# A change to a kernel

A Trainium2 kernel in raw Bass. Each change is traced through the code before it is run; then its result is given, and at the end why.

## The inputs

From the reference program:

~~~python
D_MODEL = 1024
BATCH = 1
SEQ = 512
DEPTH = 1
N_META = 16
ATT_HEADS = 8
ATT_KV_HEADS = 2
ATT_HEAD_DIM = 64
ATT_REP = ATT_HEADS // ATT_KV_HEADS
WINDOW = 128
BLOCK = 128
GLA_HEADS = 4
GLA_DK = 64
GLA_DV = 128
GLA_RANK = 16
GLA_TAU = 16.0
GLA_CHUNK = 64
N_DIR = 2
ATT_WIDTH = ATT_HEADS * ATT_HEAD_DIM
ATT_KV_WIDTH = ATT_KV_HEADS * ATT_HEAD_DIM
GLA_QK_WIDTH = GLA_HEADS * GLA_DK
GLA_WIDTH = GLA_HEADS * GLA_DV
MIX_WIDTH = ATT_WIDTH + GLA_WIDTH
PROJ_WIDTHS = (ATT_WIDTH, ATT_KV_WIDTH, ATT_KV_WIDTH, GLA_QK_WIDTH, GLA_QK_WIDTH, GLA_WIDTH, GLA_WIDTH, N_DIR * GLA_RANK)
IN_WIDTH = sum(PROJ_WIDTHS)
SPLIT_POINTS = tuple(int(v) for v in np.cumsum(PROJ_WIDTHS)[:-1])
D_FF = 2816
LN_EPS = 1e-5
DN_ALPHA = (2.0 * DEPTH) ** 0.25
DN_BETA = (8.0 * DEPTH) ** -0.25
kernel_name = "hymba_swa_gla_macaron_deepnorm_encoder"
_drawn_inputs = setup_inputs
def setup_inputs(seed: int = 0) -> dict:
    key = jax.random.key(seed)
    ks = jax.random.split(key, 24)
    nrm = jax.random.normal
    f32 = jnp.float32
    def gain(k, shape):
        return 1.0 + 0.02 * nrm(k, shape, f32)
    def small(k, shape, s=0.02):
        return s * nrm(k, shape, f32)
    return {
        'x': nrm(ks[0], (BATCH, SEQ, D_MODEL), f32),
        'meta_tokens': nrm(ks[1], (N_META, D_MODEL), f32),
        'ln_in_g': gain(ks[2], (D_MODEL,)),
        'ln_in_b': small(ks[3], (D_MODEL,)),
        'ffn1_ln_g': gain(ks[4], (DEPTH, D_MODEL)),
        'ffn1_ln_b': small(ks[5], (DEPTH, D_MODEL)),
        'ffn1_w_gate': nrm(ks[6], (DEPTH, D_MODEL, D_FF), f32) * D_MODEL ** -0.5,
        'ffn1_w_up': nrm(ks[7], (DEPTH, D_MODEL, D_FF), f32) * D_MODEL ** -0.5,
        'ffn1_w_down': nrm(ks[8], (DEPTH, D_FF, D_MODEL), f32) * (D_FF ** -0.5 * DN_BETA),
        'w_in': nrm(ks[9], (DEPTH, D_MODEL, IN_WIDTH), f32) * D_MODEL ** -0.5,
        'attn_sink': small(ks[10], (DEPTH, ATT_HEADS), 0.5),
        'gla_gate_w2': nrm(ks[11], (DEPTH, N_DIR, GLA_RANK, GLA_QK_WIDTH), f32) * GLA_RANK ** -0.5,
        'gla_gate_b': small(ks[12], (DEPTH, N_DIR, GLA_QK_WIDTH), 0.1),
        'gla_norm_g': gain(ks[13], (DEPTH, GLA_DV)),
        'w_out': nrm(ks[14], (DEPTH, MIX_WIDTH, D_MODEL), f32) * (MIX_WIDTH ** -0.5 * DN_BETA),
        'mix_ln_g': gain(ks[15], (DEPTH, D_MODEL)),
        'mix_ln_b': small(ks[16], (DEPTH, D_MODEL)),
        'ffn2_w_gate': nrm(ks[17], (DEPTH, D_MODEL, D_FF), f32) * D_MODEL ** -0.5,
        'ffn2_w_up': nrm(ks[18], (DEPTH, D_MODEL, D_FF), f32) * D_MODEL ** -0.5,
        'ffn2_w_down': nrm(ks[19], (DEPTH, D_FF, D_MODEL), f32) * (D_FF ** -0.5 * DN_BETA),
        'ffn2_ln_g': gain(ks[20], (DEPTH, D_MODEL)),
        'ffn2_ln_b': small(ks[21], (DEPTH, D_MODEL)),
    }
def setup_inputs(seed=0):
    import zlib
    import numpy as np
    out = dict(_drawn_inputs(seed))
    spreads = {}
    factors = {'attn_sink': 25.626,
     'gla_gate_b': 6.229,
     'gla_norm_g': 23.912,
     'mix_ln_g': 2.828,
     'mix_ln_b': 2.817,
     'ffn2_ln_g': 8.71,
     'ffn2_ln_b': 8.111}
    for name, (base, spread) in spreads.items():
        noise = np.random.default_rng([zlib.crc32(name.encode()), seed]).standard_normal(out[name].shape)
        drawn = base * np.exp(spread * noise) if base else spread * noise
        out[name] = __import__('jax').numpy.asarray(drawn.astype(out[name].dtype))
    for name, factor in factors.items():
        out[name] = (out[name] * factor).astype(out[name].dtype)
    return out
~~~

## The kernel

This version passes the check below. Parts that the changes do not touch are left out, as marked.

~~~python
from contextlib import ExitStack
import numpy as np
import concourse.bass as bass
from concourse import mybir
F32 = mybir.dt.float32
F16 = mybir.dt.float16
I32 = mybir.dt.int32
ALU = mybir.AluOpType
ACT = mybir.ActivationFunctionType
AX = mybir.AxisListType
LARGEST = bass.bass_isa.ReduceOp.max
P = 128
D_MODEL, SEQ, N_META = 1024, 512, 16
T = SEQ + N_META
HALF = T // 2
KD = D_MODEL // P
D_FF = 2816
KF = D_FF // P
# ... lines 19 to 25 left out
CH = 88
NCH = T // CH
# ... lines 28 to 32 left out
SINK_COL = N_META
KEYS = T + 1
# ... lines 35 to 45 left out
N_GU, N_DN = KF, KD
IN_COLS = [N_DIR * RANK + 2 * P] + [2 * P] * 8
N_IN, N_OUT = len(IN_COLS), KD // 2
GU = [0, N_GU + N_DN + N_IN + N_OUT]
DN = [GU[0] + N_GU, GU[1] + N_GU]
IN0 = DN[0] + N_DN
OUT0 = IN0 + N_IN
GU_COLS = 2 * KD * P
DN_COLS = KF * P
OUT_COLS = KD * 2 * P
SLOT = DN_COLS
# ... lines 57 to 61 left out
XF_GU, XF_IN, XF_INQ, XF_FOUND = [0, 2], 1, 3, 4
KF_A = KF - 2
HID, HID_B, MIX = [0, 3], [1, 4], 2
# ... lines 65 to 68 left out
HI_STEPS = [0, 2, 7]
# ... lines 70 to 75 left out
def build(nc, xT, params, rel_in, head_in, bias_meta, ident_in, masks_in, reset_in, w2_in,
          gate, up, down, w_in, w_out, out):
    with ExitStack() as ctx:
# ... lines 79 to 82 left out
        PS = ctx.enter_context(nc.psum_tensor("PS", [P, 8, 512], F32))
# ... lines 84 to 86 left out
        stage = sb("stage", [P, 2, SLOT])
        wsp = sb("wsp", [P, 2, 2, SLOT], F16)
        big = sb("big", [P, (KF + 2) * T])
        hid = big[:, :].rearrange("p (m t) -> p m t", m=KF + 2)
        hid_s = big[:, :].bitcast(F16).rearrange("p (m s t) -> p m s t", m=KF + 2, s=2)
# ... lines 92 to 99 left out
        wscale = sb("wscale", [P, 2])
# ... lines 101 to 111 left out
        hmax = sb("hmax", [P, KF])
# ... lines 113 to 134 left out
        pools = {"big": [big, 0, (KF + 2) * T], "arena": [arena, 0, 9616],
# ... lines 136 to 211 left out
        w_hi = sem("w_hi")
        w_ready = sem("w_ready")
# ... lines 214 to 218 left out
        h_max = sem("h_max")
# ... lines 220 to 287 left out
        def w_view(slot, part, kt, cols):
            return wsp[:, slot, part, 0:kt * cols].rearrange("p (k n) -> p k n", k=kt)
        Z = N_DIR * RANK
        TILES = ([("z", 0, 0, 0)] + [("g", i, i // 2, (Z if i < 2 else 0) + P * (i % 2)) for i in range(G_HEADS)]
# ... lines 292 to 295 left out
        LAST_OF = [max(n for n, t in enumerate(TILES) if t[2] == c) for c in range(N_IN)]
# ... lines 297 to 300 left out
        def unit_keys(n):
            blocks = [0] if n < 0 else [b for b in (n - 1, n, n + 1) if 0 <= b < NB]
            lo, hi = SINK_COL + 1 + BLOCK * blocks[0], SINK_COL + 1 + BLOCK * (blocks[-1] + 1)
            runs = [(0, hi)] if blocks[0] == 0 else [(0, SINK_COL + 1), (lo, hi)]
# ... lines 305 to 307 left out
        def chunk(ap, c):
            return ap[..., CH * c:CH * (c + 1)]
        def unit_cols(u):
            return sum(hi - lo for lo, hi in unit_keys(UNITS[u][0])[0])
# ... lines 312 to 322 left out
        def _(sp):
            def load_gu(f, m, slot):
                sp.dma_start(stage[:, slot, 0:KD * P], gate[f][m]).then_inc(w_loaded[slot], 16)
                sp.dma_start(stage[:, slot, KD * P:GU_COLS], up[f][m]).then_inc(w_loaded[slot], 16)
            def load_halves(src, slot, cols):
                h = cols // 2
                sp.dma_start(stage[:, slot, 0:h], src[:, 0:h]).then_inc(w_loaded[slot], 16)
                sp.dma_start(stage[:, slot, h:cols], src[:, h:cols]).then_inc(w_loaded[slot], 16)
# ... lines 331 to 333 left out
            for f in range(2):
                for m in range(2):
                    if f:
                        sp.wait_ge(w_ready, GU[f] + m - 1)
                    load_gu(f, m, (GU[f] + m) % 2)
                with sp.Fori(0, (N_GU - 2) // 2) as i:
                    for t in range(2):
                        sp.wait_ge(w_ready, GU[f] + 1 + t + 2 * i)
                        load_gu(f, 2 * i + 2 + t, (GU[f] + t) % 2)
                with sp.Fori(0, N_DN // 2) as i:
                    for t in range(2):
                        sp.wait_ge(w_ready, DN[f] - 1 + t + 2 * i)
                        load_halves(down[f][2 * i + t], (DN[f] + t) % 2, DN_COLS)
                if f == 0:
                    for n in range(N_IN):
                        sp.wait_ge(w_ready, IN0 + n - 1)
                        load_halves(w_in[n], (IN0 + n) % 2, KD * IN_COLS[n])
                    for n in range(N_OUT):
                        sp.wait_ge(w_ready, OUT0 + n - 1)
# ... lines 353 to 358 left out
        def _(pe):
# ... lines 360 to 364 left out
            def layer_norm(L):
                if L:
                    pe.wait_ge(res_done, 2 + KD * L - 1)
                for k in range(SHIFT_TILES[L], KD):
                    if k == KD - 1 and L:
                        squares(L, sq_sum[:, :], True)
                    if L:
                        pe.wait_ge(res_done, 2 + KD * (L - 1) + k + 1)
                    else:
                        pe.wait_ge(centred, k + 1)
                    for h in range(2):
                        mm = nc.tensor.matmul(PS[:, h, 0:HALF], ones[:, :], X[:, k, h * HALF:(h + 1) * HALF],
                                              start=k == SHIFT_TILES[L], stop=k == KD - 1)
                mm.then_inc(delta_ready, 1)
                if L == 0:
                    squares(L, sq_sum[:, :], True)
                pe.wait_ge(squared, KD * (L + 1))
                squares(L, tmp_b[:, 1, :], False).then_inc(sq_total, 1)
# ... lines 383 to 389 left out
            def gu_tile(c, slot, m, s, f, first=False):
                pe.wait_ge(w_ready, c + 1)
                pe.wait_ge(hid_done, KF * f + m + 1)
                for g, k in [(g, k) for k in range(KD) for g in range(2)] if first else [(g, k) for g in range(2) for k in range(KD)]:
                    for wp, xp in PRODUCTS:
                        if first and g == 0 and wp == 0:
                            pe.wait_ge((x_hi, x_ready)[xp], 2 * KD * f + k + 1)
                        w = wsp[:, slot, wp, (g * KD + k) * P:(g * KD + k + 1) * P]
# ... lines 398 to 401 left out
            def res_tile(r, s, w, src, kt, k_sem=None, k0=0, norm=None, split_at=None, before_b=None):
                pe.wait_ge(res_done, r + 1)
                for k in range(kt):
                    if norm is not None and k == 5:
                        shift_mean(norm)
                    if k == split_at:
                        mm.then_inc(res_ready, 1)
                        if before_b is not None:
                            pe.wait_ge(*before_b)
                    if k_sem is not None:
                        pe.wait_ge(k_sem, k0 + k + 1)
                    b = split_at is not None and k >= split_at
# ... lines 414 to 418 left out
                mm.then_inc(res_ready if split_at is None else res_ready_b, 1)
            def ffn(f):
                for m in range(2):
                    gu_tile(GU[f] + m, (GU[f] + m) % 2, m, m, f, first=m == 0)
                with pe.Fori(0, (N_GU - 2) // 2) as i:
                    for t in range(2):
                        gu_tile(GU[f] + 2 + t + 2 * i, (GU[f] + t) % 2, 2 * i + 2 + t, t, f)
                def down_tile(c, slot, r, s, first=False, norm=None, before_b=None):
                    pe.wait_ge(w_ready, c + 1)
                    res_tile(r, s, lambda p, k: wsp[:, slot, p, k * P:(k + 1) * P], lambda p, k: hid_s[:, k, p, :], KF,
                             hs_ready if first else None, KF * f, norm, KF_A, before_b)
                pe.wait_ge(hid_done, 2 + KF * (f + 1) - 1)
                for q in range(2):
                    down_tile(DN[f] + q, (DN[f] + q) % 2, 2 * KD * f + q, q, first=q == 0,
                              before_b=(hid_done, 2 + KF * (f + 1)))
                with pe.Fori(0, (N_DN - 4) // 2) as i:
# ... lines 435 to 440 left out
            def first_proj_tiles():
                pe.wait_ge(w_ready, IN0 + 1)
                for k in range(KD):
                    for n in range(2):
                        kind, _, c, col = TILES[n]
                        m = Z if kind == "z" else P
                        for wp, xp in PRODUCTS:
                            if n == 0 and wp == 0:
                                pe.wait_ge((x_hi, x_ready)[xp], KD + k + 1)
                            w = w_view(IN0 % 2, wp, KD, IN_COLS[c])[:, k, col:col + m]
# ... lines 451 to 455 left out
            def proj_tile(n):
                kind, i, c, col = TILES[n]
                ci = IN0 + c
                pe.wait_ge(w_ready, ci + 1)
# ... lines 460 to 471 left out
                elif kind == "av":
                    for t in range(NB + 1):
                        rows = N_META if t == 0 else BLOCK
                        lo = 0 if t == 0 else N_META + BLOCK * (t - 1)
                        dst = PS[0:rows, bank + 1, 0:P] if t == 0 else PS[:, bank, P * (t - 1):P * t]
                        mm = products(dst, (P, lo, lo + rows), True)
# ... lines 478 to 494 left out
            def gla_keys(j, n):
# ... lines 496 to 505 left out
                for s in range(2):
                    for d in range(N_DIR):
                        mm = nc.tensor.transpose(PS[0:CH, 6 + i % 2, (2 * s + d) * P:(2 * s + d + 1) * P],
                                                 chunk(k_ex[j][:, d, :], 2 * n + s), ident[:, :])
# ... lines 510 to 523 left out
            def a_scores(j, c):
# ... lines 525 to 531 left out
                for d in range(N_DIR):
                    for a in range(2):
                        rows = slice(DK * a, DK * (a + 1))
                        mm = nc.tensor.matmul(PS[0:CH, 2 * (n % 2) + a, d * CH:(d + 1) * CH],
                                              chunk(k_in[j][rows, d, :], c), chunk(q_in[j][rows, d, :], c),
                                              start=True, stop=True)
                mm.then_inc(a_ready, 1)
            def outputs(j, c):
# ... lines 540 to 545 left out
                for a in range(2):
# ... lines 547 to 551 left out
                    for d in dirs:
                        step = c if d == 0 else NCH - 1 - c
                        mm = nc.tensor.matmul(dst, state[j][rows, d, step, :], chunk(q_ex[j][rows, d, :], c),
# ... lines 555 to 592 left out
            def att_scores(u):
# ... lines 594 to 599 left out
                for g in range(GROUPS):
# ... lines 601 to 605 left out
                    else:
# ... lines 607 to 609 left out
                        for lo, hi in runs:
                            mm = nc.tensor.matmul(dst[:, col:col + hi - lo], q, kT[rows, lo:hi], start=True, stop=True)
                            col += hi - lo
                mm.then_inc(s_ready, 1)
            def att_transposes(u):
# ... lines 615 to 620 left out
                for g in range(GROUPS):
                    pe.wait_ge(diag_done, 2 * u + g + 1)
                    p = score_buf(2 * u + g)
                    for i, lo in enumerate([0] + [SINK_COL + 1 + BLOCK * b for b in range(len(blocks))]):
                        mm = nc.tensor.matmul(PS[:, 4 + g, i * P:(i + 1) * P], p[:, lo:lo + P], diag[:, u % 2, g, :],
# ... lines 626 to 646 left out
            layer_norm(0)
            ffn(0)
            layer_norm(1)
            first_proj_tiles()
            for n in range(2, len(TILES)):
                proj_tile(n)
                if n in LAST_OF:
                    for q in GATES_AFTER.get(LAST_OF.index(n), []):
# ... lines 655 to 672 left out
            for n in range(KD):
                c = OUT0 + n // 2
                pe.wait_ge(w_ready, c + 1)
                res_tile(KD + n, n % 2, lambda p, k: w_view(c % 2, p, KD, 2 * P)[:, k, P * (n % 2):P * (n % 2 + 1)],
                         lambda p, k: xs[:, p, k, :], KD, m_ready if n == 0 else None, norm=2 if n == SHIFT_TILES[2] else None)
            layer_norm(2)
            ffn(1)
            layer_norm(3)
        @block.scalar
        def _(act):
            act.dma_start(par[:, :], params).then_inc(par_loaded, 16)
            def square(L, k):
                if L and k >= SHIFT_TILES[L]:
                    act.wait_ge(res_done, 2 + KD * (L - 1) + k + 1)
                else:
                    act.wait_ge(centred, KD * L + k + 1)
# ... lines 689 to 695 stand in the diff
                act.wait_ge(delta_ready, L + 1)
                nc.scalar.activation(halves(delta), pair(0), ACT.Copy).then_inc(delta_out, 1)
                nc.scalar.activation(halves(delta_sq), pair(0), ACT.Square).then_inc(delta_out, 1)
# ... lines 699 to 704 stand in the diff
                        if L == 0 and k == 0:
                            act.wait_ge(b_step, B_STEPS)
                        nc.scalar.activation(xs[:, 0, k, :], X[:, k, :], ACT.Identity, scale=par_s[:, C_G[L] + k:C_G[L] + k + 1],
                                             bias=par_s[:, C_B[L] + k:C_B[L] + k + 1]).then_inc(x_hi, 1)
                    nc.scalar.activation(H[:, k, :], X[:, k, :], ACT.Identity, scale=par[:, C_G[L] + k:C_G[L] + k + 1],
                                         bias=par[:, C_B[L] + k:C_B[L] + k + 1]).then_inc(h_ready, 1)
            def split_hi(c, slot, cols):
                act.wait_ge(w_scale, 4 * c + 3)
                nc.scalar.activation(wsp[:, slot, 0, 0:cols], stage[:, slot, 0:cols], ACT.Copy,
                                     scale=wscale[:, slot:slot + 1]).then_inc(w_hi, 1)
            def silu_tile(c, slot, m, s, f):
                act.wait_ge(gu_ready, KF * f + m + 1)
                act.wait_ge(out_scale, c + 1)
# ... lines 718 to 728 stand in the diff
                        if m in (0, KF_A):
                            act.wait_ge(h_step, 4 * i + 3)
                            act.wait_ge(hid_done, 2 + KF * f + (KF_A if m == 0 else KF))
                        if m >= 2:
                            act.wait_ge(hs_ready, KF * f + m - 1)
                        nc.scalar.activation(hid_s[:, m, 0, :], hid[:, m + 2, :], ACT.Copy,
                                             scale=hscale[:, i:i + 1]).then_inc(hs_hi, 1)
                c = GU[f] + KF_A
                split_hi(c + 1, (c + 1) % 2, GU_COLS)
                hidden_hi(HI_STEPS[0], HI_STEPS[1])
                silu_tile(c, c % 2, KF_A, 0, f)
# ... lines 740 to 748 stand in the diff
                    if 0 < q < N_DN - 1 or q and f == 0:
                        act.wait_ge(res_ready_b, KD * f + q)
                        split_hi(c, c % 2, DN_COLS if q < N_DN - 1 else KD * IN_COLS[0])
                    if q >= SHIFT_TILES[L]:
                        for k in range(0 if q == SHIFT_TILES[L] else q, q + 1):
                            square(L, k)
            def proj_out(n):
                kind, i, c, _ = TILES[n]
                bank = 2 * (n % 2)
                slot = (IN0 + c) % 2
# ... lines 759 to 762 left out
                act.wait_ge(out_scale, IN0 + c + 1)
                if kind == "z":
                    last = out(halves(zT), pair(bank, Z))
                elif kind == "g":
                    last = out(halves(sg[:, i, :]), pair(bank), ACT.Silu)
                elif kind == "gv":
                    last = out(gv[:, i % NCH, 2 * P * (i // NCH):2 * P * (i // NCH + 1)], PS[0:CH, bank, 0:2 * P])
                elif kind == "aq":
# ... lines 771 to 774 left out
                    last = out(qT[:, i, HALF:T], PS[:, bank + 1, 0:HALF])
                elif kind == "ak":
                    out(kT[:, 0:N_META], PS[:, bank, 0:N_META])
                    out(kT[:, N_META + 1:HALF + 1], PS[:, bank, N_META:HALF])
                    last = out(kT[:, HALF + 1:KEYS], PS[:, bank + 1, 0:HALF])
                elif kind == "av":
                    out(av[:, 1:NB + 1, :], PS[:, bank, :].rearrange("p (t n) -> p t n", n=P))
                    last = out(av[0:N_META, 0, :], PS[0:N_META, bank + 1, 0:P])
                else:
                    last = out(halves({"gq": gqT, "gk": gkT}[kind][:, i, :]), pair(bank))
                last.then_inc(proj_done, 1)
# ... lines 786 to 817 left out
            def outputs_out(j, c):
                n = j * NCH + c
                act.wait_ge(o_ready, n + 1)
                nc.scalar.activation(chunk(gO[:, 2 * j:2 * j + 2, :], c), PS[:, 4:6, 0:CH], ACT.Copy).then_inc(o_done, 1)
# ... lines 822 to 865 left out
                    act.wait_ge(o_final, 2)
                for g in range(GROUPS):
                    act.wait_ge(pt_ready, 2 * u + g + 1)
                    nc.scalar.activation(PT[:, g, 0:k, j * P:(j + 1) * P],
                                         PS[:, 4 + g, 0:k * P].rearrange("p (k n) -> p k n", n=P), ACT.Copy).then_inc(pt_out, 1)
            for k in range(KD):
# ... lines 872 to 878 stand in the diff
            act.dma_start(w2[:, :, :], w2_in).then_inc(const_loaded, 16)
            act.dma_start(rel[:, :], rel_in).then_inc(const_loaded, 16)
# ... lines 881 to 889 stand in the diff
                        gates(q)
                    if TILES[n][2] in DECAYS_AT:
                        decays(0, [DECAYS_AT[TILES[n][2]]])
                proj_out(n)
                if n == LAST_QUERY:
                    for i in range(NCH // 2):
# ... lines 896 to 905 left out
                nc.scalar.activation(xs[:, 0, k, :], mix[:, k, :], ACT.Copy, scale=hscale[:, MIX:MIX + 1]).then_inc(m_hi, 1)
            for n in range(N_OUT):
                c = OUT0 + n + 1
                if n:
                    act.wait_ge(res_ready, KD + 2 * n)
                split_hi(c, c % 2, OUT_COLS if n < N_OUT - 1 else GU_COLS)
# ... lines 912 to 918 stand in the diff
        def _(dve):
            def centre(L):
                dve.wait_ge(mean_ready, L + 1)
# ... lines 922 to 932 stand in the diff
                def split_lo(k):
                    dve.wait_ge(h_ready, KD * L + k + 1)
                    nc.vector.scalar_tensor_tensor(xs[:, 1, k, :], H[:, k, :], xscale[:, L:L + 1], xs[:, 0, k, :],
                                                   ALU.mult, ALU.subtract).then_inc(x_ready, 1)
                for k in range(KD):
                    if k == 0:
                        dve.wait_ge(shifted0, L + 1)
                    else:
                        dve.wait_ge(shifted, (KD - 1) * L + k)
                    nc.vector.tensor_tensor(X[:, k, :], X[:, k, :], rstd[:, :], ALU.mult).then_inc(normed, 1)
                    if k >= 2 and L < 3:
                        split_lo(k - 2)
                if L < 3:
                    split_lo(KD - 2)
                    split_lo(KD - 1)
            def scale_of(largest, e, neg, scale, inv, signal, at):
                nc.vector.tensor_scalar(e, largest.bitcast(I32), EXP_MASK, None, ALU.bitwise_and).then_inc(signal, 1)
                dve.wait_ge(signal, at + 1)
                nc.vector.tensor_scalar(neg, e, (EXP_TOP + 1) * EXP_ONE, -1.0, ALU.max, ALU.mult).then_inc(signal, 1)
                dve.wait_ge(signal, at + 2)
                nc.vector.tensor_scalar(scale.bitcast(I32), neg, (2 * 127 + EXP_TOP) * EXP_ONE, None, ALU.add).then_inc(signal, 1)
                nc.vector.tensor_scalar(inv.bitcast(I32), neg, -1.0, -EXP_TOP * EXP_ONE, ALU.mult, ALU.add).then_inc(signal, 1)
            def hidden_max(m):
                nc.vector.tensor_reduce(hmax[:, :].unsqueeze(2)[:, m, :], hid[:, m + 2, :], AX.X, ALU.max,
                                        apply_absolute_value=True).then_inc(h_max, 1)
            def chunk_max(c, slot, half_c, cols, tile=None, tile_at=0):
                one = slice(slot, slot + 1)
                if tile is not None:
                    dve.wait_ge(hid_done, 2 + tile_at + tile + 1)
                dve.wait_ge(w_loaded[slot], 32 * half_c + 32)
                nc.vector.tensor_reduce(cmax[:, one], stage[:, slot, 0:cols], AX.X, ALU.max,
                                        apply_absolute_value=True).then_inc(w_max, 1)
                if tile is not None:
                    hidden_max(tile)
            def split(c, slot, cols, xf=None, used=None):
                chunk_scale(c, slot, xf, used)
                chunk_lo(c, slot, cols)
            def chunk_scale(c, slot, xf=None, used=None):
                one = slice(slot, slot + 1)
                dve.wait_ge(w_all, c + 1)
                scale_of(call[:, one], cexp[:, one], cneg[:, one], wscale[:, one], winv[:, one], w_scale, 4 * c)
                if used is not None:
                    dve.wait_ge(proj_done, used)
                if xf is not None:
                    out_scale_of(c, slot, xf)
            def chunk_lo(c, slot, cols):
                one = slice(slot, slot + 1)
                dve.wait_ge(w_hi, c + 1)
                nc.vector.scalar_tensor_tensor(wsp[:, slot, 1, 0:cols], stage[:, slot, 0:cols], wscale[:, one],
                                               wsp[:, slot, 0, 0:cols], ALU.mult, ALU.subtract).then_inc(w_ready, 1)
            def out_scale_of(c, slot, xf):
                dve.wait_ge(w_scale, 4 * c + 4)
                nc.vector.tensor_tensor(oscale[:, slot:slot + 1], winv[:, slot:slot + 1], xinv[:, xf:xf + 1],
                                        ALU.mult).then_inc(out_scale, 1)
            def hidden_tile(m, slot, s, f):
                dve.wait_ge(silu_ready, KF * f + m + 1)
                nc.vector.scalar_tensor_tensor(halves(hid[:, m + 2, :]), pair(4 * s + 2), oscale[:, slot:slot + 1],
                                               halves(tmp_a[:, s, :]), ALU.mult, ALU.mult).then_inc(hid_done, 1)
            def residual_tile(n, s, r, slot, r_b=None):
                dve.wait_ge(res_ready, r + 1)
                sum_a = nc.vector.scalar_tensor_tensor(halves(X[:, n, :]), pair(2 * s), oscale[:, slot:slot + 1], halves(H[:, n, :]),
                                                       ALU.mult, ALU.add)
                if r_b is None:
                    sum_a.then_inc(res_done, 1)
                else:
# ... lines 998 to 1000 left out
                    nc.vector.scalar_tensor_tensor(halves(X[:, n, :]), pair(4 + 2 * s), oscale_b[:, slot:slot + 1],
                                                   halves(X[:, n, :]), ALU.mult, ALU.add).then_inc(res_done, 1)
            def back_scale(i, share):
# ... lines 1004 to 1007 left out
                nc.vector.tensor_scalar(xinv[:, XF_FOUND + i:XF_FOUND + i + 1], hinv[:, one], share, None, ALU.mult).then_inc(xf_done, 1)
            def ffn(f):
                def step(m):
                    c = GU[f] + m
                    last = m == KF - 1
# ... lines 1013 to 1019 stand in the diff
                    nc.vector.tensor_reduce(hm[:, i:i + 1], hmax[:, first:last], AX.X, ALU.max).then_inc(h_max, 1)
                def hidden_lo(first, last):
                    for m in range(first, last):
                        i = HID[f] if m < KF_A else HID_B[f]
                        dve.wait_ge(hs_hi, KF * f + m + 1)
                        nc.vector.scalar_tensor_tensor(hid_s[:, m, 1, :], hid[:, m + 2, :], hscale[:, i:i + 1], hid_s[:, m, 0, :],
                                                       ALU.mult, ALU.subtract).then_inc(hs_ready, 1)
                step(0)
                step(1)
                with dve.Fori(0, (N_GU - 4) // 2) as i:
                    for t in range(2):
                        m, c, slot = 2 + t + 2 * i, GU[f] + 2 + t + 2 * i, (GU[f] + t) % 2
                        chunk_max(c + 1, 1 - slot, (GU[f] + t + 3) // 2 + i, GU_COLS, m - 1, KF * f)
                        split(c + 1, 1 - slot, GU_COLS, XF_GU[f])
                        hidden_tile(m, slot, t, f)
                c, f0 = GU[f] + KF_A, KF * f
                slot, other = c % 2, (c + 1) % 2
                chunk_max(c + 1, other, (c + 1) // 2, GU_COLS, KF_A - 1, f0)
                largest_hidden(HID[f], 0, KF_A, 0)
                chunk_scale(c + 1, other, XF_GU[f])
                back_scale(HID[f], 0.5 / ALPHA)
                chunk_lo(c + 1, other, GU_COLS)
                chunk_max(c + 2, slot, (c + 2) // 2, DN_COLS)
                hidden_tile(KF_A, slot, 0, f)
                chunk_scale(c + 2, slot)
                hidden_lo(LO_STEPS[0], LO_STEPS[1])
                chunk_lo(c + 2, slot, DN_COLS)
                hidden_lo(LO_STEPS[1], LO_STEPS[2])
                chunk_max(c + 3, other, (c + 3) // 2, DN_COLS, KF_A, f0)
                hidden_tile(KF_A + 1, other, 1, f)
                chunk_scale(c + 3, other)
                hidden_lo(LO_STEPS[2], LO_STEPS[3])
                dve.wait_ge(hid_done, 2 + KF * (f + 1))
                hidden_max(KF - 1)
                largest_hidden(HID_B[f], KF_A, KF, 1)
# ... lines 1055 to 1061 stand in the diff
                    out_scale_of(c, c % 2, XF_FOUND + HID[f])
                    nc.vector.tensor_tensor(oscale_b[:, c % 2:c % 2 + 1], winv[:, c % 2:c % 2 + 1],
                                            xinv[:, XF_FOUND + HID_B[f]:XF_FOUND + HID_B[f] + 1],
# ... lines 1065 to 1070 stand in the diff
                        centre(2 * f + 1)
                        dve.wait_ge(centred, KD * (2 * f + 2))
                    dve.wait_ge(out_scale, c + 1)
                    dve.wait_ge(out_scale_b, KD * f + q + 1)
                    residual_tile(q, q % 2, 2 * KD * f + q, c % 2, KD * f + q)
            def gates(q):
# ... lines 1077 to 1084 left out
                nc.vector.tensor_tensor(lg, lg, tmp_a[:, q % 2, :], ALU.subtract).then_inc(log_gate, 1)
                dve.wait_ge(log_gate, q + 1)
                nc.vector.tensor_tensor_scan(v, reset[:, :], lg, 0.0, ALU.mult, ALU.add).then_inc(scanned, 1)
                dve.wait_ge(scanned, q + 1)
                nc.vector.tensor_copy(B_end[:, q, :], v.rearrange("p (c t) -> p c t", c=NCH)[:, :, CH - 1]).then_inc(ends_done, 1)
                if d == 1:
                    dve.wait_ge(ends_done, q + 1)
                    nc.vector.tensor_tensor(v, v, lg, ALU.subtract).then_inc(decay_done, 1)
            def exponents(j, d):
# ... lines 1094 to 1100 left out
                    nc.vector.tensor_tensor(a, v, v[:, :, MID:MID + 1].to_broadcast([P, NCH, CH]),
                                            ALU.subtract).then_inc(rel_a, 1)
                    nc.vector.tensor_tensor(b, B_end[:, q, :].unsqueeze(2).to_broadcast([P, NCH, CH]), v,
                                            ALU.subtract).then_inc(rel_b, 1)
# ... lines 1105 to 1107 left out
            def decayed(j, d):
                    q = N_DIR * j + d
                    dve.wait_ge(dec_exp, 4 * q + 1)
                    nc.vector.tensor_tensor(q_in[j][:, d, :], q_in[j][:, d, :], gqT[:, j, :], ALU.mult).then_inc(dec_dve, 1)
                    dve.wait_ge(dec_exp, 4 * q + 2)
                    nc.vector.tensor_tensor(k_in[j][:, d, :], k_in[j][:, d, :], gkT[:, j, :], ALU.mult).then_inc(dec_dve, 1)
            def state_step(j, s):
# ... lines 1115 to 1118 left out
                for d in range(N_DIR):
# ... lines 1120 to 1124 left out
                    else:
                        dve.wait_ge(end_exp, q + 1)
                        nc.vector.scalar_tensor_tensor(state[j][:, d, s + 1, :], state[j][:, d, s, :], E_end[:, q, c:c + 1],
                                                       new, ALU.mult, ALU.add).then_inc(st_done, 1)
            def mask_scores(j, c):
# ... lines 1130 to 1132 left out
                nc.vector.tensor_tensor(both.rearrange("p (a d t) -> p a d t", d=2, a=2),
                                        PS[0:CH, 2 * (n % 2):2 * (n % 2) + 2, 0:2 * CH].rearrange("p a (d t) -> p a d t", d=2),
                                        masks[:, :, :].unsqueeze(1).to_broadcast([CH, 2, N_DIR, CH]),
                                        ALU.mult).then_inc(a_masked, 1)
# ... lines 1137 to 1163 left out
            def norm_step(n):
# ... lines 1165 to 1170 left out
                else:
                    dve.wait_ge(o_rstd, 4 * (h + 1))
                    dve.wait_ge(o_gated, h + 1)
                    nc.vector.scalar_tensor_tensor(o, o, par[:, C_NORM:C_NORM + 1], rms, ALU.mult, ALU.mult).then_inc(o_final, 1)
# ... lines 1175 to 1196 left out
            def att_recip(u):
# ... lines 1198 to 1203 left out
                for g in range(GROUPS):
                    i = 2 * u + g
                    dve.wait_ge(p_rec, i + 1)
                    nc.vector.tensor_scalar(diag[:, u % 2, g, :], ident[:, :], srec[:, i:i + 1], None, ALU.mult).then_inc(diag_done, 1)
# ... lines 1208 to 1220 left out
            def layer_norm_scales():
# ... lines 1222 to 1226 left out
                nc.vector.scalar_tensor_tensor(bound[:, :], gain_bias[:, :, 0], D_MODEL ** 0.5, gain_bias[:, :, 1],
                                               ALU.mult, ALU.add).then_inc(b_step, 1)
# ... lines 1229 to 1231 left out
                nc.vector.tensor_scalar(xinv[:, XF_INQ:XF_INQ + 1], xinv[:, XF_IN:XF_IN + 1], DH ** -0.5, None,
                                        ALU.mult).then_inc(b_step, 1)
                for L in range(3):
                    nc.vector.tensor_scalar(par_s[:, 16 * L:16 * L + 16], par[:, 16 * L:16 * L + 16], xscale[:, L:L + 1], None,
                                            ALU.mult).then_inc(b_step, 1)
                dve.wait_ge(b_step, B_STEPS)
            layer_norm_scales()
            dve.wait_ge(x_loaded[0], 16)
            for n in range(1, SHIFT_TILES[0]):
                add_tile(nc.vector, dve, 0, n)
            dve.wait_ge(x_loaded[1], 16)
            centre(0)
# ... lines 1244 to 1253 stand in the diff
                    chunk_max(c, c % 2, c // 2, KD * 2 * P)
                d = DECAYS_AT.get(i)
# ... lines 1256 to 1262 stand in the diff
                    dve.wait_ge(out_scale, c + 1)
                    nc.vector.tensor_tensor(qscale[:, t[1]:t[1] + 1], oscale[:, c % 2:c % 2 + 1], head[:, t[1]:t[1] + 1],
                                            ALU.mult).then_inc(q_scale, 1)
                for q in GATES_AFTER.get(i - 1, []):
                    gates(q)
                if d is not None:
# ... lines 1269 to 1287 left out
            for k in range(KD):
                dve.wait_ge(m_hi, k + 1)
                nc.vector.scalar_tensor_tensor(xs[:, 1, k, :], mix[:, k, :], hscale[:, MIX:MIX + 1], xs[:, 0, k, :],
                                               ALU.mult, ALU.subtract).then_inc(m_ready, 1)
            dve.wait_ge(xf_done, MIX + 1)
            for n in range(N_OUT):
                c = OUT0 + n
                out_scale_of(c, c % 2, XF_FOUND + MIX)
                last = n == N_OUT - 1
                cols = GU_COLS if last else OUT_COLS
                chunk_max(c + 1, (c + 1) % 2, (c + 1) // 2, cols)
                split(c + 1, (c + 1) % 2, cols, XF_GU[1] if last else None)
                if 2 * n == SHIFT_TILES[2]:
                    centre(2)
                    dve.wait_ge(centred, KD * 3)
                dve.wait_ge(out_scale, c + 1)
# ... lines 1304 to 1310 stand in the diff
        def _(pool):
            nc.gpsimd.memset(ones[:, :], 1.0 / D_MODEL).then_inc(ready0, 1)
            nc.gpsimd.memset(ones_dv[:, :], 1.0 / DV).then_inc(ready0, 1)
            nc.gpsimd.memset(eps[:, 0:1], EPS).then_inc(ready0, 1)
            nc.gpsimd.memset(eps[:, 1:2], EPS / ALPHA ** 2).then_inc(ready0, 1)
# ... lines 1316 to 1321 stand in the diff
            def add_squares(L, first, last):
                for n in range(first, last + 1):
                    pool.wait_ge(squared, KD * L + n + 1)
                    if n > 1:
                        pool.wait_ge(sq_summed, (KD - 2) * L + n - 1)
                    nc.gpsimd.tensor_tensor(sq_sum[:, :], tmp_b[:, 0, :] if n == 1 else sq_sum[:, :], tmp_b[:, n % 2, :],
                                            ALU.add).then_inc(sq_summed, 1)
            def add_tiles(L, first, last):
                for n in range(first, last + 1):
                    pool.wait_ge(res_done, 2 + KD * (L - 1) + n + 1)
                    add_tile(nc.gpsimd, pool, L, n)
            def shift_tiles(L):
                pool.wait_ge(delta_out, 2 * L + 1)
                for k in range(1, KD):
                    nc.gpsimd.tensor_tensor(X[:, k, :], X[:, k, :], delta, ALU.subtract).then_inc(shifted, 1)
            def hidden_chunks(f):
                for c in range(GU[f] + 2, DN[f]):
                    over_all(c, c % 2)
                pool.wait_ge(h_max, (KF + 2) * f + KF_A + 1)
# ... lines 1341 to 1348 stand in the diff
                    c = DN[f] + q + 1
                    if 0 < q < N_DN - 1 or q and f == 0:
                        over_all(c, c % 2)
                    if q == 1:
                        add_tiles(L, 1, 1)
                    elif 1 < q < SHIFT_TILES[L]:
# ... lines 1355 to 1358 left out
                if f == 0:
                    over_all(IN0 + 1, (IN0 + 1) % 2)
                shift_tiles(L)
            def over_all_h(i):
                nc.gpsimd.partition_all_reduce(hall[:, i:i + 1], hm[:, i:i + 1], P, LARGEST).then_inc(h_all, 1)
# ... lines 1364 to 1373 left out
            nc.gpsimd.tensor_tensor(sinks[:, :], par[:, C_SINK:C_SINK + HEADS], head[:, REP:REP + HEADS], ALU.mult).then_inc(sinks_done, 1)
            down_chunks(0)
            def decays(j, dirs=range(N_DIR)):
                for d in dirs:
                    q = N_DIR * j + d
                    pool.wait_ge(dec_exp, 4 * q + 3)
                    nc.gpsimd.tensor_tensor(q_ex[j][:, d, :], q_ex[j][:, d, :], gqT[:, j, :], ALU.mult).then_inc(dec_pool, 1)
                    pool.wait_ge(dec_exp, 4 * q + 4)
                    nc.gpsimd.tensor_tensor(k_ex[j][:, d, :], k_ex[j][:, d, :], gkT[:, j, :], ALU.mult).then_inc(dec_pool, 1)
            for i in range(N_IN):
                if i:
                    over_all(IN0 + i + 1, (IN0 + i + 1) % 2)
                if i in DECAYS_AT:
                    decays(0, [DECAYS_AT[i]])
            def gate_outputs(j):
                for h in (2 * j, 2 * j + 1):
                    pool.wait_ge(o_sq, h + 1)
                    nc.gpsimd.tensor_tensor(gO[:, h, :], gO[:, h, :], sg[:, h, :], ALU.mult).then_inc(o_gated, 1)
# ... lines 1392 to 1407 left out
            over_all_h(MIX)
# ... lines 1409 to 1414 left out
            over_all(GU[1] + 1, (GU[1] + 1) % 2)
# ... lines 1416 to 1453 left out
    cols = [v.reshape(KD, P).T for v in (ln_in_g, ln_in_b, ffn1_ln_g, ffn1_ln_b, mix_ln_g, mix_ln_b, ffn2_ln_g, ffn2_ln_b)]
# ... lines 1455 to 1494 left out
~~~

## The check

Each version is built for the chip and then run in the instruction-level simulator with its race detector on. The run must end, and the outputs must be finite and agree with the reference within bounds. A version can fail by a data race, a semaphore race, a deadlock, NaN or inf, wrong values, a read of memory that it has not written, or a refusal by the build. The simulator fills memory that was never written with NaN and refuses most reads of bytes that still belong to an earlier tile.

## Change 1, to the kernel above

~~~diff
--- before.py
+++ after.py
@@ -689,7 +689,7 @@
                 if k >= 2:
                     act.wait_ge(sq_summed, (KD - 2) * L + max(1, k - 2))
                 nc.scalar.activation(tmp_b[:, k % 2, :], X[:, k, :], ACT.Square).then_inc(squared, 1)
-            def layer_norm(L):
+            def layer_norm(L, chunk=None):
                 if L == 0:
                     act.wait_ge(par_loaded, 16)
                     act.wait_ge(ready0, 5)
@@ -699,6 +699,8 @@
                 act.wait_ge(var_ready, L + 1)
                 e = min(L, 1)
                 nc.scalar.activation(std[:, :], std[:, :], ACT.Sqrt, bias=eps[:, e:e + 1]).then_inc(std_ready, 1)
+                if chunk is not None:
+                    split_hi(*chunk)
                 for k in range(KD):
                     act.wait_ge(normed, KD * L + k + 1)
                     if L < 3:
@@ -718,11 +720,16 @@
                 nc.scalar.activation(halves(tmp_a[:, s, :]), pair(4 * s), ACT.Silu,
                                      scale=oscale[:, slot:slot + 1]).then_inc(silu_ready, 1)
             def ffn(f):
-                with act.Fori(0, (N_GU - 2) // 2) as i:
+                for m in range(2):
+                    c = GU[f] + m
+                    if m:
+                        split_hi(c + 1, (c + 1) % 2, GU_COLS)
+                    silu_tile(c, c % 2, m, m, f)
+                with act.Fori(0, (N_GU - 4) // 2) as i:
                     for t in range(2):
-                        c, slot = GU[f] + t + 2 * i, (GU[f] + t) % 2
+                        c, slot = GU[f] + 2 + t + 2 * i, (GU[f] + t) % 2
                         split_hi(c + 1, 1 - slot, GU_COLS)
-                        silu_tile(c, slot, 2 * i + t, t, f)
+                        silu_tile(c, slot, 2 * i + 2 + t, t, f)
                 def hidden_hi(first, last):
                     for m in range(first, last):
                         i = HID[f] if m < KF_A else HID_B[f]
@@ -740,9 +747,8 @@
                 split_hi(c + 2, c % 2, DN_COLS)
                 hidden_hi(HI_STEPS[1], HI_STEPS[2])
                 silu_tile(c + 1, (c + 1) % 2, KF_A + 1, 1, f)
-                hidden_hi(HI_STEPS[2], KF_A)
                 split_hi(c + 3, (c + 1) % 2, DN_COLS)
-                hidden_hi(KF_A, KF)
+                hidden_hi(HI_STEPS[2], KF)
                 L = 2 * f + 1
                 for q in range(N_DN):
                     c = DN[f] + q + 1
@@ -872,7 +878,7 @@
                 square(0, k)
                 if k == 3:
                     split_hi(0, 0, GU_COLS)
-            layer_norm(0)
+            layer_norm(0, (GU[0] + 1, 1, GU_COLS))
             act.dma_start(ident[:, :], ident_in).then_inc(const_loaded, 16)
             act.dma_start(masks[:, :, :], masks_in).then_inc(const_loaded, 16)
             act.dma_start(reset[:, :], reset_in).then_inc(const_loaded, 16)
@@ -881,9 +887,9 @@
             act.dma_start(head[:, :], head_in).then_inc(const_loaded, 16)
             act.dma_start(bias_m[:, :, :], bias_meta).then_inc(const_loaded, 16)
             ffn(0)
-            layer_norm(1)
+            layer_norm(1, (IN0 + 1, (IN0 + 1) % 2, KD * 2 * P))
             for n in range(len(TILES)):
-                if n == 0 or n - 1 in LAST_OF:
+                if n - 1 in LAST_OF:
                     c = IN0 + TILES[n][2] + 1
                     split_hi(c, c % 2, KD * 2 * P)
                     for q in GATES_AFTER.get(TILES[n][2] - 1, []):
@@ -912,7 +918,7 @@
                 if 2 * n >= SHIFT_TILES[2]:
                     for k in range(0 if 2 * n == SHIFT_TILES[2] else 2 * n, 2 * n + 2):
                         square(2, k)
-            layer_norm(2)
+            layer_norm(2, (GU[1] + 1, (GU[1] + 1) % 2, GU_COLS))
             ffn(1)
             layer_norm(3)
         @block.vector
@@ -922,11 +928,13 @@
                 for k in range(KD):
                     x = halves((X if L == 0 or k < SHIFT_TILES[L] else H)[:, k, :])
                     nc.vector.scalar_tensor_tensor(x, pair(6), -float(KD) / SHIFT_TILES[L], x, ALU.mult, ALU.add).then_inc(centred, 1)
-            def layer_norm(L):
+            def layer_norm(L, chunk=None):
                 dve.wait_ge(delta_out, 2 * L + 2)
                 dve.wait_ge(sq_total, L + 1)
                 nc.vector.tensor_tensor(halves(std[:, :]), pair(4), halves(delta_sq), ALU.subtract).then_inc(var_ready, 1)
                 nc.vector.tensor_tensor(X[:, 0, :], X[:, 0, :], delta, ALU.subtract).then_inc(shifted0, 1)
+                if chunk is not None:
+                    chunk_scale(*chunk)
                 dve.wait_ge(std_ready, L + 1)
                 nc.vector.reciprocal(rstd[:, :], std[:, :]).then_inc(rstd_ready, 1)
                 dve.wait_ge(rstd_ready, L + 1)
@@ -1013,7 +1021,9 @@
                     cols = DN_COLS if last else GU_COLS
                     if m:
                         chunk_max(c + 1, (c + 1) % 2, (c + 1) // 2, cols, m - 1, KF * f)
-                    split(c + 1, (c + 1) % 2, cols, None if last else XF_GU[f])
+                        split(c + 1, (c + 1) % 2, cols, None if last else XF_GU[f])
+                    else:
+                        chunk_lo(c + 1, (c + 1) % 2, cols)
                     hidden_tile(m, c % 2, m % 2, f)
                 def largest_hidden(i, first, last, reductions):
                     dve.wait_ge(h_max, (KF + 2) * f + last + reductions)
@@ -1055,7 +1065,6 @@
                 hidden_lo(LO_STEPS[3], KF_A)
                 back_scale(HID_B[f], 0.5 / ALPHA)
                 hidden_lo(KF_A, KF)
-                chunk_lo(c + 3, other, DN_COLS)
                 dve.wait_ge(xf_done, HID_B[f] + 1)
                 for q in range(N_DN):
                     c = DN[f] + q
@@ -1065,6 +1074,8 @@
                                             ALU.mult).then_inc(out_scale_b, 1)
                     if 0 < q < N_DN - 1 or q and f == 0:
                         cols, xf = (DN_COLS, None) if q < N_DN - 1 else (KD * IN_COLS[0], XF_IN)
+                        if q == 1:
+                            dve.wait_ge(w_ready, c + 1)
                         chunk_max(c + 1, (c + 1) % 2, (c + 1) // 2, cols)
                         split(c + 1, (c + 1) % 2, cols, xf)
                     if q == SHIFT_TILES[2 * f + 1]:
@@ -1244,10 +1255,10 @@
             chunk_max(0, 0, 0, GU_COLS)
             split(0, 0, GU_COLS, XF_GU[0])
             chunk_max(1, 1, 0, GU_COLS)
-            layer_norm(0)
+            layer_norm(0, (1, 1, XF_GU[0]))
             ffn(0)
             chunk_max(IN0 + 1, (IN0 + 1) % 2, (IN0 + 1) // 2, KD * 2 * P)
-            layer_norm(1)
+            layer_norm(1, (IN0 + 1, (IN0 + 1) % 2, XF_IN))
             for i in range(N_IN):
                 c = IN0 + i + 1
                 if i:
@@ -1256,7 +1267,10 @@
                 if d is not None:
                     exponents(0, d)
                 xf = None if i == N_IN - 1 else XF_INQ if i + 1 in (2, 6, 7) else XF_IN
-                split(c, c % 2, KD * 2 * P, xf, 2 + LAST_OF[i - 1] + 1 if i and xf is not None else None)
+                if i:
+                    split(c, c % 2, KD * 2 * P, xf, 2 + LAST_OF[i - 1] + 1 if xf is not None else None)
+                else:
+                    chunk_lo(c, c % 2, KD * 2 * P)
                 for t in [t for t in TILES if t[0] == "aq" and t[2] == i + 1]:
                     if t[1] == 0:
                         dve.wait_ge(const_loaded, 16 * N_CONST)
@@ -1304,7 +1318,7 @@
                 for t in range(2):
                     residual_tile(2 * n + t, t, KD + 2 * n + t, c % 2)
             chunk_max(GU[1] + 1, (GU[1] + 1) % 2, (GU[1] + 1) // 2, GU_COLS)
-            layer_norm(2)
+            layer_norm(2, (GU[1] + 1, (GU[1] + 1) % 2, XF_GU[1]))
             ffn(1)
             layer_norm(3)
         @block.gpsimd
@@ -1316,6 +1330,17 @@
             nc.gpsimd.memset(kT[:, SINK_COL:SINK_COL + 1], 0.0).then_inc(ready0, 1)
             for n, s in enumerate((hid_done, hid_done, res_done, res_done, proj_done, proj_done)):
                 nc.gpsimd.memset(credit[:, n:n + 1], 0.0).then_inc(s, 1)
+            def chunk_lo(c, slot, f):
+                pool.wait_ge(w_ready, c)
+                pool.wait_ge(w_hi, c + 1)
+                h = DN_COLS // 2
+                for a in (0, h):
+                    lo = nc.gpsimd.scalar_tensor_tensor(wsp[:, slot, 1, a:a + h], stage[:, slot, a:a + h], wscale[:, slot:slot + 1],
+                                                        wsp[:, slot, 0, a:a + h], ALU.mult, ALU.subtract)
+                    if a == 0:
+                        pool.wait_ge(h_max, (KF + 2) * (f + 1))
+                        over_all_h(HID_B[f])
+                lo.then_inc(w_ready, 1)
             def over_all(c, slot):
                 pool.wait_ge(w_max, c + 1)
                 nc.gpsimd.partition_all_reduce(call[:, slot:slot + 1], cmax[:, slot:slot + 1], P, LARGEST).then_inc(w_all, 1)
@@ -1341,8 +1366,7 @@
                 over_all_h(HID[f])
                 for c in (DN[f], DN[f] + 1):
                     over_all(c, c % 2)
-                pool.wait_ge(h_max, (KF + 2) * (f + 1))
-                over_all_h(HID_B[f])
+                chunk_lo(c, c % 2, f)
             def down_chunks(f):
                 L = 2 * f + 1
                 for q in range(N_DN):
~~~

### Trace

1. The diff, hunk by hunk.
- Act `layer_norm` gains `chunk` and calls `split_hi(*chunk)` after Sqrt: wsp hi, `w_hi`.
- Act `ffn`: tiles 0 and 1 are peeled, `Fori` drops to 9 trips, and the split of GU+1 goes.
- Act `ffn` tail: `split_hi(c + 3)` comes before `hidden_hi(HI_STEPS[2], KF)`.
- Act calls for L=0, 1, 2 pass chunks 1, IN0+1, GU[1]+1. The n==0 split goes.
- DVE `layer_norm` gains `chunk_scale` after `shifted0`: wscale, winv, oscale, `w_scale`, `out_scale`.
- DVE `step(0)` and projection i=0 keep only `chunk_lo`.
- DVE drops `chunk_lo(c + 3)` and at q==1 waits `w_ready >= c+1`.
- DVE calls pass the same chunks with XF_GU[0], XF_IN, XF_GU[1].
- Pool gains a `chunk_lo` of two halves with `over_all_h(HID_B[f])` between them, incrementing `w_ready`.

2. Numbers. KF=22, KF_A=20, KD=8, N_IN=9, N_OUT=4. GU=[0,43], DN=[22,65], IN0=30, OUT0=39. DN_COLS=2816, so h=1408, and the two halves cover columns 0..1408 and 1408..2816. In `ffn`, c=GU+20, so c+1=GU+21, c+2=DN and c+3=DN+1. In Pool's `hidden_chunks` the loop leaves c=DN+1. The chunk taken from DVE is therefore the chunk given to Pool.

3. Are Act's splits still one per chunk, in order? For f=0, chunk 0 is split before `layer_norm(0)` and chunk 1 inside it. The peeled m=1 splits 2. The `Fori` first trip has c=2,3 and splits 3,4; a middle trip i=4 has c=10,11 and splits 11,12; the last, i=8, has c=18,19 and splits 19,20. The tail splits 21, 22, 23. Silu tiles run 0,1, then 2..19, then 20,21. The sequence has no gap, and `slot=(GU[f]+t)%2` keeps parity because the offset is 2+2i.

4. Does `w_scale` keep its count? `split_hi` waits `4*c+3`, and DVE adds 4 per chunk. DVE scales 0 in `split`, 1 in `layer_norm(0)`, then `step(0)` scales none, and `step(1)` splits GU+2. At L=1, chunk 30 is scaled at q=7 and 31 in `layer_norm(1)`; i=0 then does only `chunk_lo(31)`. At L=2, chunk 43 is scaled at n=3 and 44 in `layer_norm(2)`. The `xf` values match the old ones: for i=0 the old expression gave XF_IN with `used` None. Counts agree, `out_scale` too.

5. Can the new wait in Act's `layer_norm` form a cycle? Act waits on `w_scale` from DVE's `chunk_scale`, which sits before DVE's `std_ready` wait. The only wait on another engine there is DVE's on `w_all >= c+1`, from Pool's `over_all(c)`. DVE's `chunk_max` of 1, 31 and 44 precedes the `layer_norm` call each time. For L=1 Pool prints `over_all(IN0 + 1` before `shift_tiles(L)`; `over_all(GU[1] + 1` is printed too. Pool's call for chunk 1 is in left-out lines; even behind `shift_tiles(0)` it would need only `delta_out`, already sent by Act. No cycle appears in what is printed.

6. Does the earlier `split_hi` overwrite weights PE still reads? Chunk 31 uses slot 1, last held by chunk 29, the last down tile. Act passed `delta_ready >= L+1`, whose increment comes from a matmul issued after `ffn(0)`. The Trainium skill's TensorE page says MATMULs start and complete in program order, so chunk 29 has been read. Chunk 44 over 42 in slot 0 closes the same way. For chunk 1 the slot is new. DVE's overwrite of wscale in that slot follows its own `w_hi` wait for the older chunk.

7. oscale: DVE writes slot 1 for chunk 31, whose older readers are the residual tiles on DVE itself; DVE has passed `delta_out`, which follows them through `res_done`. For chunk 44 the same holds for chunk 42. Act's projection reads of oscale lie before OUT chunks already rewrote that slot.

8. Removed n==0 branch: it also held `GATES_AFTER.get(-1)` and the decay check for chunk 0. Those tables are left out; gates for chunk −1 cannot exist, and a decay at chunk 0 would precede any gate.

9. Pool's `chunk_lo` inputs. `w_hi >= c+1` covers wsp hi. Act's own `w_scale >= 4c+3` precedes it, so wscale is ordered. stage was waited on by DVE's `chunk_max`, before `w_max`, before Pool's `over_all(DN+1)`. WAR on the lo half: chunk 21 had slot 1; Act waited `gu_ready` for tile 21 in `silu_tile(c + 1)` before `split_hi(c + 3)`, so PE is finished.

10. Is `w_ready` with two incrementing engines a semaphore race? Pool waits `w_ready >= c` = DN+1, so DVE's chunk DN has counted. DVE's next increment is the split at q==1, chunk DN+2, and q=0 splits nothing. At q==1, c=DN+1, so it waits `DN+2`, met only by Pool. SP loads DN+2 at `w_ready >= DN+1` into DN's slot, and DN+3 at DN+2 into Pool's slot. Every count has one producer; the same wait guards wscale against DN+3.

11. Only the second half carries `then_inc`. Does that cover the first half? The GPSIMD page says a core starts N+1 after its share of N, and completion joins all eight cores with writes landed. Both halves use the same partitions, so the second's completion implies the first's. The reduce between them touches hm and hall only, and its cross-core input is guarded by `h_max`.

12. Pool deadlock at `h_max >= 24*(f+1)`? DVE reaches that through `hidden_max(KF - 1)` and `largest_hidden`, needing hid tile 21 and `hidden_lo(LO_STEPS[2], LO_STEPS[3])`. Those need Act's `hidden_hi` from 7, now behind `split_hi(DN+1)`, which needs `chunk_scale(c + 3)`, placed earlier on DVE, and Pool's earlier `over_all(DN+1)`. If LO_STEPS[2] exceeded 7, DVE would wait for a hi that is behind that split. LO_STEPS is left out; HI_STEPS[2]=7 requires at least 5 low parts before tile 21, and nothing printed shows it above 7.

13. Operand rules: `scalar_tensor_tensor` on GpSimd reads and writes SBUF only, with a [P,1] fp32 scalar from wscale; no PSUM is involved. The Trainium skill does not list this op for GpSimd or forbid it, so some build risk remains. `over_all_h` is defined before Pool calls it.

14. Weighing: no certain fault emerged. The riskiest access is Pool writing `wsp[:, slot, 1]` for DN+1, closed by `pool.wait_ge(w_hi, c + 1)` and, for successors, DVE's `dve.wait_ge(w_ready, c + 1)`. Residual risks are LO_STEPS and the engine's acceptance of the op. The forecast is a pass.

Verdict before the run: it passes the check (chance of passing: 80 in 100).

### Result

The version was refused by the build.

~~~text
ValueError: I-7690: Engine Pool is invalid for TensorScalarPtr instruction. Must be DVE. A scalar_tensor_tensor runs only on the Vector engine (DVE), and the compiler refuses the program. Use nc.vector.scalar_tensor_tensor
  line 1324, in build: @block.gpsimd
  line 1395, in _: hidden_chunks(0)
  line 1369, in hidden_chunks: chunk_lo(c, c % 2, f)
  line 1338, in chunk_lo: lo = nc.gpsimd.scalar_tensor_tensor(wsp[:, slot, 1, a:a + h], stage[:, slot, a:a + h], wscale[:, slot:slot + 1],
~~~

## Trying a fix

I-7690 refuses Pool's `nc.gpsimd.scalar_tensor_tensor`, which lowers to a TensorScalarPtr that only DVE accepts. The added Pool `chunk_lo` uses it for `stage * wscale - hi`, and `hidden_chunks(0)` reaches it first. Step 13 left this as a build risk without deciding it. Moving the line back to DVE would undo the transfer of chunk DN+1. Pool already runs `tensor_tensor`, so a repair can form the product and the difference with two of those, `wscale` broadcast along the columns, and a semaphore wait between them. The product can lie in `stage`: Act's read precedes `w_hi`, DVE's `chunk_max` read precedes `w_max`, and SP's reload of the slot waits for `w_ready` to reach DN+2. No other printed Pool line uses the op.

~~~diff
--- before.py
+++ after.py
@@ -212,4 +212,5 @@
         w_hi = sem("w_hi")
         w_ready = sem("w_ready")
+        lo_step = sem("lo_step")
         out_scale = sem("out_scale")
         out_scale_b = sem("out_scale_b")
@@ -1335,8 +1336,12 @@
                 pool.wait_ge(w_hi, c + 1)
                 h = DN_COLS // 2
-                for a in (0, h):
-                    lo = nc.gpsimd.scalar_tensor_tensor(wsp[:, slot, 1, a:a + h], stage[:, slot, a:a + h], wscale[:, slot:slot + 1],
-                                                        wsp[:, slot, 0, a:a + h], ALU.mult, ALU.subtract)
+                for n, a in enumerate((0, h)):
+                    nc.gpsimd.tensor_tensor(stage[:, slot, a:a + h], stage[:, slot, a:a + h],
+                                            wscale[:, slot:slot + 1].to_broadcast([P, h]), ALU.mult).then_inc(lo_step, 1)
+                    pool.wait_ge(lo_step, 3 * f + 2 * n + 1)
+                    lo = nc.gpsimd.tensor_tensor(wsp[:, slot, 1, a:a + h], stage[:, slot, a:a + h],
+                                                 wsp[:, slot, 0, a:a + h], ALU.subtract)
                     if a == 0:
+                        lo.then_inc(lo_step, 1)
                         pool.wait_ge(h_max, (KF + 2) * (f + 1))
                         over_all_h(HID_B[f])
~~~

Pool then forms the low part with `tensor_tensor` only. Three increments of `lo_step` per `f` put each difference after its product, and the wait for 3f+3 also covers the first difference. Where the scale is a power of two, the separate product rounds nothing extra. Risks are the two-dimensional `to_broadcast`, the mixed F32 and F16 operands on Pool, and a fault of order that the refusal hid, `LO_STEPS` above all. They weigh less than the argument for a pass. Chance of passing: 80 in 100.

The patched version passed the check.

The run confirms that Pool's `tensor_tensor` accepts the broadcast `wscale` and the mixed F32 and F16 operands, and that the change's waits end without a race or deadlock; the patched version was not run on a chip. The patch cures the fault for the check and keeps the whole change. It gives up the single fused instruction per half and overwrites `stage`. The wait of the second half also covers the first difference, and no run tested whether that is needed.

## Why change 1 failed

The rule that decides the case comes from the message: the compiler takes a `scalar_tensor_tensor` on the Vector engine only. Where its operands lie and how its semaphores are ordered play no part. Before the change the low part of chunk `DN[f] + 1` came from `chunk_lo(c + 3, other, DN_COLS)` in the Vector queue, which issues the same operation through `nc.vector`, so the build had nothing to refuse.

On a chip. The build refuses this version, so no program exists and nothing reaches a chip.

The trace in hindsight. Step 13 went wrong. It checked that the operands lie in SBUF and left the engine's acceptance of the operation at "some build risk remains". Reach to the memory does not show that the engine takes the instruction.

The printed code gave a warning: every other printed `scalar_tensor_tensor` stands under `nc.vector`, while Pool's printed compute is `memset`, `tensor_tensor` and `partition_all_reduce`. The Trainium skill's GPSIMD page names `memset` and `tensor_copy` as common operations and discusses `tensor_tensor`, `iota` and `tensor_reduce`. That pattern was a warning and no proof; the message supplies the rule. Step 14 named this risk but ranked it as residual.

Step 12 asks the right question: `hidden_lo(LO_STEPS[1], LO_STEPS[2])` stands before `chunk_scale(c + 3, other)` on the Vector queue, so an `LO_STEPS[2]` above 7 would wait for a high part that is behind the split of `c + 3`. The refused build left this open. The patched version keeps that order and its run ended, so no such deadlock occurred. The order of step 10 on `w_ready` also passed the check there, with the low part formed by two instructions per half.

To carry over. When a change moves an instruction to another engine, check that this engine accepts that instruction, apart from whether it can reach the operands' memory; by this message `scalar_tensor_tensor` is for the Vector engine only.
